# A change to a kernel

A Trainium2 kernel in raw Bass. Each change is traced through the code before it is run; then its result is given, and at the end why.

## The inputs

From the reference program:

~~~python
D_MODEL = 1024
BATCH = 1
SEQ = 512
DEPTH = 2
DEC_BATCH = 8
DEC_SEQ = 16
PAST_LEN = 256
CHUNK = 64
D_CONV = 512
N_CONV_HEADS = 8
CONV_WIDTH = 3
D_POOL = 512
POOL_WINDOWS = (2, 4, 8, 16)
N_POOL_GROUPS = len(POOL_WINDOWS)
POOL_GROUP = D_POOL // N_POOL_GROUPS
POOL_STATE = max(POOL_WINDOWS) - 1
D_MIX = D_CONV + D_POOL
D_IN = 3 * D_CONV + D_POOL
D_FF = 2816
N_MEM = 256
N_XHEADS = 4
XHEAD_DIM = D_MODEL // N_XHEADS
EPS = 1e-6
kernel_name = "hybrid_conv_pool_streaming_encoder_step"
_drawn_inputs = setup_inputs
def setup_inputs(seed: int = 0) -> dict:
    key = jax.random.key(seed)
    ks = jax.random.split(key, 24)
    nrm = lambda k, shape, s: jax.random.normal(k, shape, jnp.float32) * s
    return {
        "x_prompt": nrm(ks[0], (BATCH, SEQ, D_MODEL), 1.0),
        "x_sample": nrm(ks[1], (DEC_BATCH, DEC_SEQ, D_MODEL), 1.0),
        "mem_prompt": nrm(ks[2], (BATCH, N_MEM, D_MODEL), 1.0),
        "cache_mem_k": nrm(ks[3], (DEPTH, DEC_BATCH, N_MEM, N_XHEADS, XHEAD_DIM), 1.0),
        "cache_mem_v": nrm(ks[4], (DEPTH, DEC_BATCH, N_MEM, N_XHEADS, XHEAD_DIM), 1.0),
        "state_conv": nrm(ks[5], (DEPTH, DEC_BATCH, CONV_WIDTH - 1, D_CONV), 1.0),
        "state_pool": nrm(ks[6], (DEPTH, DEC_BATCH, POOL_STATE, D_POOL), 1.0),
        "ffn_norm": 1.0 + nrm(ks[7], (DEPTH, 2, D_MODEL), 0.05),
        "ffn_w_in": nrm(ks[8], (DEPTH, 2, D_MODEL, 2 * D_FF), D_MODEL ** -0.5),
        "ffn_w_out": nrm(ks[9], (DEPTH, 2, D_FF, D_MODEL), D_FF ** -0.5),
        "mix_norm": 1.0 + nrm(ks[10], (DEPTH, D_MODEL), 0.05),
        "mix_w_in": nrm(ks[11], (DEPTH, D_MODEL, D_IN), D_MODEL ** -0.5),
        "conv_w": nrm(ks[12], (DEPTH, CONV_WIDTH, D_CONV), CONV_WIDTH ** -0.5),
        "pool_w": nrm(ks[13], (DEPTH, N_POOL_GROUPS, POOL_GROUP, POOL_GROUP), POOL_GROUP ** -0.5),
        "pool_scale": 1.0 + nrm(ks[14], (DEPTH, D_POOL), 0.05),
        "mix_w_out": nrm(ks[15], (DEPTH, D_MIX, D_MODEL), D_MIX ** -0.5),
        "xattn_norm": 1.0 + nrm(ks[16], (DEPTH, D_MODEL), 0.05),
        "mem_norm": 1.0 + nrm(ks[17], (DEPTH, D_MODEL), 0.05),
        "xattn_wq": nrm(ks[18], (DEPTH, D_MODEL, D_MODEL), D_MODEL ** -0.5),
        "xattn_wkv": nrm(ks[19], (DEPTH, D_MODEL, 2 * D_MODEL), D_MODEL ** -0.5),
        "xattn_wo": nrm(ks[20], (DEPTH, D_MODEL, D_MODEL), D_MODEL ** -0.5),
        "final_norm": 1.0 + nrm(ks[21], (D_MODEL,), 0.05),
    }
def setup_inputs(seed=0):
    import zlib
    import numpy as np
    out = dict(_drawn_inputs(seed))
    spreads = {}
    factors = {'xattn_norm': 8.0}
    for name, (base, spread) in spreads.items():
        noise = np.random.default_rng([zlib.crc32(name.encode()), seed]).standard_normal(out[name].shape)
        drawn = base * np.exp(spread * noise) if base else spread * noise
        out[name] = __import__('jax').numpy.asarray(drawn.astype(out[name].dtype))
    for name, factor in factors.items():
        out[name] = (out[name] * factor).astype(out[name].dtype)
    return out
~~~

## The kernel

This version passes the check below. Parts that the changes do not touch are left out, as marked.

~~~python
import concourse.bass as bass
from concourse import mybir
from contextlib import ExitStack
D = 1024
P = 128
DEPTH = 2
TP, NB, TD = 512, 8, 16
T = TP + NB * TD
HT = T // 2
DC = 512
DFF = 2816
NMEM = 256
# ... lines 13 to 16 left out
KC = D // P
# ... lines 18 to 21 left out
G_FFN, G_NEXT, G_MIX, G_ATT, G_MEM, G_PSCALE, G_CONV = (0, 8), 16, 24, 32, 40, 48, 52
N_FFN = 25
# ... lines 24 to 28 left out
N_MIX = 34
# ... lines 30 to 33 left out
N_ATT = 41
I_FFN = (0, N_FFN + N_MIX + N_ATT)
# ... lines 36 to 49 left out
STEPS = 7
# ... lines 51 to 56 left out
F_B11, F_B21, F_N1, F_B22, F_N2, F_T3, F_T4 = range(7)
# ... lines 58 to 60 left out
def weights_at(h):
    r, strassen = h % H_LAYER, None
    swapped = H_KV <= r < H_WO
    for f in (H_FFN0, H_FFN1):
        if f <= r < f + RING_FFN:
# ... lines 66 to 70 left out
            strassen = r % STEPS if r < n else None
# ... lines 72 to 79 left out
class Counts:
    def __init__(self, eng, sems, settled, settles=False):
        self.settled = settled
        self.eng, self.sems, self.n, self.last, self.settles = eng, sems, {}, None, settles
    def value(self, name, more=0):
        return self.n.get(name, 0) + more
    def take(self, name, n=1):
        self.n[name] = self.n.get(name, 0) + n
        self.eng.wait_ge(self.sems[name], self.value(name))
        if self.settles:
            self.settle()
    def settle(self):
        self.eng.sem_inc(self.settled, 1)
    def note(self, name, n=1):
        self.n[name] = self.n.get(name, 0) + n
    def did(self, name):
        self.note(name)
        self.last = name
    def own(self):
        if self.last:
            self.eng.wait_ge(self.sems[self.last], self.value(self.last))
def program(nc, x_prompt, x_sample, mem_prompt, cache_k, cache_v, state_conv, state_pool, ffn_norm,
# ... lines 102 to 108 left out
    with ctx:
        def sb(name, shape, dt=f32):
            return ctx.enter_context(nc.sbuf_tensor(name, shape, dt))
        xT = sb("xT", [P, KC, T])
        XF = sb("XF", [P, 17920], f32r)
        low = nc.sbuf_base
# ... lines 115 to 118 left out
        F = nc.alloc_sbuf_tensor_at("F", [P, 11392], f32, offset=low - 7680 * 4)
        Mf, mrow3, stage = F[:, 2048:9088], F[:, 9088:10624], F[:, 10624:11392]
# ... lines 121 to 126 stand in the diff
        memT = sb("memT", [P, KC, NMEM])
        sqsum = sb("sqsum", [P, T])
        rstd = sb("rstd", [P, T])
        ident = sb("ident", [P, P])
        onesd = sb("onesd", [P, P])
# ... lines 132 to 139 left out
        tmp = [Mf[:, i * T:(i + 1) * T] for i in range(4)]
        gate, val = tmp[0:2], tmp[2:4]
        sq = [Mf[:, 5632 + i * T:5632 + (i + 1) * T] for i in range(2)]
# ... lines 143 to 148 stand in the diff
        p_ext = [Mf[:, 2580 + i * 776:2580 + i * 776 + PX] for i in range(2)]
        u_ext = [Mf[:, 4132 + i * UX:4132 + (i + 1) * UX] for i in range(2)]
# ... lines 151 to 166 left out
        names = """prod_ready m_copied psum_read sum_made gate_f32 diff_made b12_made q_made t4_made
            x_loaded0 x_loaded1 x_loaded2 x_loaded3 x_loaded4 x_copied mem_copied counts_made mem_loaded rows_loaded misc_loaded consts raw_full0 raw_full1 w_hi w_ready item_ready
            item_done mem_sq mem_ms mem_rstd xn_hi x_sq xn_ready sq_added norm_log rstd_ready gate_silu hid_f32
            hid_hi hid_ready par_ready pw_hi pw_ready part_hi memx_ready exp_done prob_ready nmax_ready nmax_dec mem_scaled settled_sp settled_pool settled_act settled_dve settled_pe stage_free stage_sent
            kv_sent k_sent kv_clear dec_zeroed k_turned k_copied scores_done q_placed dec_exp p_scaled p_turned p_placed
            raw_used o_copied o_turned o_hi o_placed a_step v_step gain_loaded ms_made ms_read y_turned y_made y_sent""".split()
        S = {n: ctx.enter_context(nc.semaphore(n)) for n in names}
        def slot_of(n):
            return (n + N_PRO + sum(n >= k for k in SKIPS)) % 4
        def in_slots(w):
            b = slot_of(I_FFN[w] + 1)
            return (b, (b + 3) % 4), (b + 1) % 4, (b + 2) % 4
        def form(f):
            return XF[:, f * 2560:(f + 1) * 2560].rearrange("p (a k t) -> p a k t", a=2, k=4)
        def value(f, k, n=1):
            o = f * 2560 - 10240 + 1280 + k * HT
            return F[:, o:o + n * HT]
# ... lines 184 to 190 left out
        def bank(s, b, lo=0, hi=512):
            return psum[:, (2 * s + b) * 512 + lo:(2 * s + b) * 512 + hi]
# ... lines 193 to 212 left out
        def turned_output(i):
            return bank(OUT_SLOT, 0).rearrange("p (b c h t) -> p b c h t", b=2, c=2, h=4)[:, :, i, :, 0:16]
        block = ctx.enter_context(nc.Block())
        @block.sync
        def _(sp):
# ... lines 218 to 223 left out
            used = [0, 0]
            ring = [0]
            def load(u, ap, k=KC):
# ... lines 227 to 229 left out
                ring[0] += 2
                used[u] = ring[0]
# ... lines 232 to 237 left out
            def freed(u):
                if used[u]:
                    sp.wait_ge(S["w_ready"], used[u])
                    c.settle()
            def ffn_loads(l, w):
                for g, (k, g0) in enumerate(zip(GROUPS, GSTART)):
                    for i in range(0, k // 2):
                        for u in range(2):
                            freed(u)
                            load_rows(l, w, i * 256 + g0 * P, u)
                        used[0], used[1] = ring[0] + 4, ring[0] + STEPS
                        ring[0] += STEPS
                    for i in range(0, 2):
                        for u in range(2):
                            freed(u)
                            load(u, ffn_w_out[ds(l, 1), w, g0 * P:(g0 + k) * P, ds(i * 512 + u * 256, 256)], k)
# ... lines 254 to 298 left out
        def _(pool):
# ... lines 300 to 304 left out
            nc.gpsimd.memset(onesd[:, :], 1.0 / D).then_inc(S["consts"], 1)
# ... lines 306 to 342 left out
            pool.wait_ge(S["item_done"], done_value(DEPTH - 1, I_FFN[1] + FFN_OUT[2]))
            pool.dma_start(gain_row, final_norm.partition_broadcast(P)).then_inc(S["gain_loaded"], 16)
        @block.scalar
        def _(act):
            c = Counts(act, S, S["settled_act"])
            def split(h):
                strassen, u, half, opens = weights_at(h)
                if strassen and u < 2:
                    c.take(f"raw_full{u}", 32)
                elif strassen and u in (2, 5):
                    c.take("sum_made", 3 if u == 2 else 1)
                elif opens:
                    c.take(f"raw_full{u}", 16)
                c.own()
                nc.scalar.activation(w_half(0, h), raw_half(h), ACT.Copy).then_inc(S["w_hi"], 1)
                c.did("w_hi")
            def hi_part(m, gcol):
                c.own()
                nc.scalar.activation(X[:, 0, m, :], xT[:, m, :], ACT.Copy, scale=parl[:, gcol + m:gcol + m + 1])\
                    .then_inc(S["xn_hi"], 1)
                c.did("xn_hi")
            def square(m, forms=False):
                c.own()
                nc.scalar.activation(sqsum[:, :] if m == 0 else (sq_forms if forms else sq)[m % 2], xT[:, m, :], ACT.Square)\
                    .then_inc(S["x_sq"], 1)
                c.did("x_sq")
            def form_hi(out, in_, scale):
                c.own()
                nc.scalar.activation(out, in_, ACT.Copy, scale=scale).then_inc(S["xn_hi"], 1)
                c.did("xn_hi")
            def gain(gcol, m):
                return parl[:, gcol + m:gcol + m + 1]
            def first_half(k, gcol):
                form_hi(form(F_B11)[:, 0, k, :], xT[:, k, 0:HT], gain(gcol, k))
            def gained(k, gcol):
                c.own()
                nc.scalar.activation(value(F_T3, k), xT[:, k, HT:T], ACT.Copy, scale=gain(gcol, k))\
                    .then_inc(S["b12_made"], 1)
                c.did("b12_made")
# ... lines 382 to 391 stand in the diff
                    gained(m, gcol)
                    difference(m, gcol)
                else:
                    second_half(m - 4, gcol)
            def third_form():
                form_hi(form(F_T3)[:, 0, :, :], value(F_T3, 0, 4).rearrange("p (k t) -> p k t", k=4), 1.0)
            def late_forms(gcol):
                for k in range(4):
                    form_hi(form(F_B22)[:, 0, k, :], xT[:, 4 + k, HT:T], gain(gcol, 4 + k))
            def last_form():
                c.take("t4_made", 4)
                form_hi(form(F_T4)[:, 0, :, :], value(F_T4, 0, 4).rearrange("p (k t) -> p k t", k=4), -1.0)
            def norm_part(m, gcol, forms):
                if forms:
# ... lines 406 to 408 left out
                square(m, forms)
            def rms(n):
                c.take("item_ready")
                act.wait_ge(S["counts_made"], PS + 1)
                c.own()
                nc.scalar.activation(two(rstd[:, :]), tok(slot_of(n)), ACT.Ln, bias=eps).then_inc(S["norm_log"], 1)
                c.did("norm_log")
                c.note("item_done")
                c.own()
                nc.scalar.activation(rstd[:, :], rstd[:, :], ACT.Exp, scale=-0.5).then_inc(S["rstd_ready"], 1)
                c.did("rstd_ready")
            def hidden_hi(out, v):
                c.take("hid_f32")
                c.own()
                nc.scalar.activation(out, v, ACT.Copy).then_inc(S["hid_hi"], 1)
                c.did("hid_hi")
# ... lines 425 to 427 left out
            for i in range(2):
                c.own()
                nc.scalar.activation(Mf[:, 5 * D:6 * D], mem_rows[:, i, :], ACT.Square,
                                     accum_out=small[:, i:i + 1]).then_inc(S["mem_sq"], 1)
                c.did("mem_sq")
            act.wait_ge(S["mem_ms"], 1)
            c.own()
            nc.scalar.activation(small[:, 2:4], small[:, 2:4], ACT.Sqrt).then_inc(S["mem_rstd"], 1)
            c.did("mem_rstd")
            for t in (1, 3):
                act.wait_ge(S["item_ready"], t + 2)
                c.own()
                nc.scalar.activation(xT[:, :, t * P:(t + 1) * P], slot((t + 1) % 4).rearrange("p (k t) -> p k t", k=KC),
                                     ACT.Copy).then_inc(S["x_copied"], 1)
                c.did("x_copied")
            c.note("item_ready", N_PRO)
            c.take("item_done", 4)
            c.note("item_done", 4)
            c.take("par_ready")
# ... lines 447 to 452 stand in the diff
                nc.scalar.activation(memT[:, :, i * P:(i + 1) * P], slot(2 + i).rearrange("p (k t) -> p k t", k=KC),
                                     ACT.Copy).then_inc(S["mem_copied"], 1)
# ... lines 455 to 468 stand in the diff
                    act.wait_ge(S["hid_ready"], before - 4 + seen)
# ... lines 470 to 475 stand in the diff
                nc.scalar.activation(buf[:, 0:HT], buf[:, 0:HT], ACT.Silu, scale=sign).then_inc(S["gate_silu"], 1)
                c.did("gate_silu")
# ... lines 478 to 509 stand in the diff
                split(h + 7)
                result_hi(mid1, 2 * i, 0)
                silu(mid5, -1.0)
                result_hi(mid5, 2 * i + 1, 1)
                c.take("prod_ready")
                split(h + 8)
                silu(mid2)
                c.take("prod_ready")
                if ends:
                    result_hi(mid2, 2 * i, 1)
                    c.take("prod_ready")
                    silu(last_res)
                    split(h + 9)
                    result_hi(last_res, 2 * i + 1, 0)
                    split(h + 10)
                else:
                    split(h + 9)
                    result_hi(mid2, 2 * i, 1)
                    c.take("prod_ready")
                    split(h + 10)
                c.note("hid_ready", 4)
            def update(m, h, gcol=None, more=True, forms=False):
                c.take("item_ready")
                c.take("item_done")
                if gcol is not None:
                    norm_part(m, gcol, forms)
                if more:
                    split(h + 4)
            def mix_rows(l):
                act.wait_ge(S["hid_ready"], c.value("hid_ready"))
# ... lines 540 to 544 left out
                act.dma_start(mrow[0:NB * 2, 2, :], state_conv[ds(l, 1)].rearrange("a b t f -> (a b t) f"))\
                    .then_inc(S["misc_loaded"], 16)
            def ffn(l, w, last=False):
# ... lines 548 to 553 stand in the diff
                    for m in range(KC):
                        c.take("item_ready")
                        c.take("item_done")
                        if g == 2 and last:
                            square(m)
                        elif g == 2:
                            norm_part(m, (G_MIX, G_NEXT)[w], w == 1)
                        if not (g == 2 and last and m >= 4):
                            split(h + m + 4)
                        if g == 2 and w == 0 and m == 0:
# ... lines 564 to 571 stand in the diff
                c.own()
                nc.scalar.activation(pw[:, 0, :, :], mrow[:, 0, :].rearrange("p (g f) -> p g f", g=4), ACT.Copy)\
                    .then_inc(S["pw_hi"], 1)
                c.did("pw_hi")
# ... lines 576 to 578 left out
                for kind, e in MIX_STEPS:
                    c.take("item_ready")
                    if (kind, e) == ("P", 0):
                        rms(I_MIX + 1)
                    n = I_MIX + (M_PW[e] if kind == "W" else 0)
                    if kind == "W":
                        c.own()
                        nc.scalar.activation(two(H[:, 0, 4 + e, :]), tok(slot_of(n)), ACT.Copy,
                                             scale=parl[:, G_PSCALE + e:G_PSCALE + e + 1]).then_inc(S["part_hi"], 1)
                        c.did("part_hi")
# ... lines 589 to 592 left out
                    if kind == "B":
# ... lines 594 to 600 left out
                def mem_hi():
                    for k in range(KC):
                        c.own()
                        nc.scalar.activation(memx[:, 0, k, :], memT[:, k, :], ACT.Copy,
                                             scale=parl[:, G_MEM + k:G_MEM + k + 1]).then_inc(S["part_hi"], 1)
                        c.did("part_hi")
                for m in range(KC):
                    c.take("item_ready")
                    if m == 0:
                        rms(I_ATT)
# ... lines 611 to 613 left out
                    c.own()
                    nc.scalar.activation(H[:, 0, m, :], val[m % 2], ACT.Copy).then_inc(S["hid_hi"], 1)
                    c.did("hid_hi")
                    c.note("hid_ready")
                    split(hl + H_Q + 4 + m)
                def part_hi(out, in_):
                    c.own()
                    nc.scalar.activation(out, in_, ACT.Copy).then_inc(S["part_hi"], 1)
                    c.did("part_hi")
                h = hl + H_KV
                for kind, e in ATT_STEPS:
                    c.take("item_ready")
                    n = dict(K=A_KB, k=A_TK, V=A_VB, S=A_S, T=A_TP, O=A_PV)[kind][e]
                    s = slot_of(I_ATT + n)
                    if kind == "k":
                        part_hi(KTp[:, 0, 2 * e:2 * e + 2, :], bank(s, 0).rearrange("p (c m) -> p c m", c=2))
# ... lines 630 to 657 left out
                def copy_keys(first):
                    for j in range(4):
# ... lines 660 to 664 left out
                        c.did("k_copied")
                def exps():
                    c.take("nmax_dec")
                    for b in range(2):
                        c.own()
                        last = "dec_exp" if b else "a_step"
                        nc.scalar.activation(p_dec[:, b, :], bank(SCORE_SLOT, 0, b * 256, (b + 1) * 256), ACT.Exp,
                                             bias=small[:, 40 + b:41 + b], scale=1.0 / 16,
                                             accum_out=small[:, 42 + b:43 + b]).then_inc(S[last], 1)
                        c.did(last)
                def output_hi(n):
                    c.take("o_turned")
                    for i in range(2):
                        c.own()
# ... lines 679 to 682 left out
                        c.did(last)
# ... lines 684 to 695 left out
                for m in range(KC):
                    update(m, hl + H_WO + m, G_FFN[1], True, True)
                ffn(l, 1, l + 1 == DEPTH)
            act.wait_ge(S["ms_read"], 2)
            c.own()
# ... lines 701 to 707 left out
        def _(dve):
            c = Counts(dve, S, S["settled_dve"])
            TT = nc.vector.tensor_tensor
            def step(name="v_step"):
                c.own()
                c.did(name)
                return S[name]
            def split(h):
                c.take("w_hi")
                s = step("w_ready")
                TT(w_half(1, h), raw_half(h), w_half(0, h).bitcast(f32), ALU.subtract).then_inc(s, 1)
            def weight_sums(h, *which):
                for i in which if weights_at(h)[0] else ():
                    if i < 2:
                        dve.wait_ge(S[f"raw_full{i}"], loads_before(h, i) + 32)
                    out, a, b = ((blocks(wsum), quarter(0, 1), quarter(0, 0)),
                                 (quarter(0, 1), quarter(0, 1), quarter(1, 1)),
                                 (quarter(0, 0), quarter(0, 0), quarter(0, 1)),
# ... lines 726 to 734 stand in the diff
                s = step("xn_ready")
                nc.vector.scalar_tensor_tensor(out=X[:, 1, m, :], in0=xT[:, m, :],
# ... lines 737 to 739 left out
            def add_square(m, forms=False):
                c.take("x_sq")
                if m:
                    s = step("sq_added")
                    TT(sqsum[:, :], sqsum[:, :], (sq_forms if forms else sq)[m % 2], ALU.add).then_inc(s, 1)
            def form_lo(f, k, in_, scale):
                c.take("xn_hi")
                s = step("xn_ready")
                hi = form(f)[:, 0, k, :].bitcast(f32)
                nc.vector.scalar_tensor_tensor(out=form(f)[:, 1, k, :], in0=in_, scalar=scale, in1=hi, op0=ALU.mult,
                                               op1=ALU.subtract).then_inc(s, 1)
            def gain(gcol, m):
                return parl[:, gcol + m:gcol + m + 1]
            def first_half(k, gcol):
                form_lo(F_B11, k, xT[:, k, 0:HT], gain(gcol, k))
            def differ(k):
                s = step("diff_made")
# ... lines 757 to 763 stand in the diff
                nc.vector.scalar_tensor_tensor(out=value(F_T3, k), in0=xT[:, m, HT:T], scalar=gain(gcol, m),
                                               in1=value(F_T3, k), op0=ALU.mult, op1=ALU.subtract).then_inc(s, 1)
# ... lines 766 to 773 stand in the diff
                    first_half(m, gcol)
                    difference(m, gcol)
                else:
                    second_half(m - 4, gcol)
            def third_form():
                c.take("xn_hi")
                s = step("xn_ready")
                TT(form(F_T3)[:, 1, :, :], value(F_T3, 0, 4).rearrange("p (k t) -> p k t", k=4),
                   form(F_T3)[:, 0, :, :].bitcast(f32), ALU.subtract).then_inc(s, 1)
            def late_forms(gcol):
                for k in range(4):
                    form_lo(F_B22, k, xT[:, 4 + k, HT:T], gain(gcol, 4 + k))
            def last_values(gcol):
                for k in range(4):
                    s = step("t4_made")
                    nc.vector.scalar_tensor_tensor(out=value(F_T4, k), in0=xT[:, 4 + k, 0:HT],
                                                   scalar=gain(gcol, 4 + k), in1=value(F_T4, k), op0=ALU.mult,
                                                   op1=ALU.subtract).then_inc(s, 1)
            def last_form():
                c.take("xn_hi")
                s = step("xn_ready")
                nc.vector.scalar_tensor_tensor(out=form(F_T4)[:, 1, :, :],
                                               in0=value(F_T4, 0, 4).rearrange("p (k t) -> p k t", k=4), scalar=-1.0,
                                               in1=form(F_T4)[:, 0, :, :].bitcast(f32), op0=ALU.mult,
                                               op1=ALU.subtract).then_inc(s, 1)
            def lo_part(m, gcol, forms):
                if forms:
# ... lines 801 to 803 left out
                add_square(m, forms)
            def scaled(out, n):
                s = step("item_done")
                TT(two(out), tok(slot_of(n)), two(rstd[:, :]), ALU.mult).then_inc(s, 1)
# ... lines 808 to 818 left out
            nc.vector.tensor_copy(par[:, :], bank(0, 0, 0, N_PAR)).then_inc(s, 1)
            def layer_gains(l):
                s = step()
                nc.vector.tensor_copy(parl[:, 0:G_MIX], par[:, ds(l * 2 * KC, 3 * KC)]).then_inc(s, 1)
                for g, r in zip((G_MIX, G_ATT, G_MEM), range(R_GAINS, R_PSCALE, 2 * KC)):
                    s = step()
                    nc.vector.tensor_copy(parl[:, g:g + KC], par[:, ds(l * KC + r, KC)]).then_inc(s, 1)
                s = step()
                nc.vector.tensor_copy(parl[:, G_PSCALE:G_CONV], par[:, ds(l * 4 + R_PSCALE, 4)]).then_inc(s, 1)
                s = step("par_ready")
                nc.vector.tensor_copy(parl[:, G_CONV:], par[:, ds(l * 12 + R_CONV, 12)]).then_inc(s, 1)
            layer_gains(0)
            for t in range(5):
# ... lines 832 to 835 left out
                nc.vector.tensor_copy(xT[:, :, t * P:(t + 1) * P],
                                      slot((t + 1) % 4).rearrange("p (k t) -> p k t", k=KC)).then_inc(s, 1)
            dve.wait_ge(S["x_copied"], 2)
            c.own()
            dve.sem_inc(S["item_done"], 2)
            c.note("item_done", 2)
# ... lines 842 to 862 stand in the diff
                c.take("item_ready", taken)
                c.take("rstd_ready")
                c.own()
                dve.sem_inc(S["item_done"], 1)
                c.note("item_done")
            def combine(buf, s_, prod, mid):
                dve.wait_ge(S["prod_ready"], prod)
                dve.wait_ge(S["m_copied"], mid)
                s = step("psum_read")
                TT(two(buf), tok(s_), two(buf), ALU.add).then_inc(s, 1)
            def normed(buf, t, both):
                s = step("gate_f32")
                r = rstd[:, t * HT:(t + 1) * HT]
                if both:
                    TT(two(buf), two(buf), r.unsqueeze(1).broadcast_to([P, 2, HT]), ALU.mult).then_inc(s, 1)
                else:
                    TT(buf[:, 0:HT], buf[:, 0:HT], r, ALU.mult).then_inc(s, 1)
            def gated_up(buf, v, sign):
                c.take("gate_silu")
                s = step("hid_f32")
                nc.vector.scalar_tensor_tensor(out=buf[:, HT:T], in0=v, scalar=sign, in1=buf[:, 0:HT], op0=ALU.mult,
                                               op1=ALU.mult).then_inc(s, 1)
            def result_lo(buf, chunk, t):
                c.take("hid_hi")
                s = step("hid_ready")
                TT(H[:, 1, chunk, t * HT:(t + 1) * HT], buf[:, HT:T],
                   H[:, 0, chunk, t * HT:(t + 1) * HT].bitcast(f32), ALU.subtract).then_inc(s, 1)
            pairs_done = [0]
            def last_normed(A, both):
                dve.wait_ge(S["prod_ready"], STEPS * pairs_done[0])
                s = step("gate_f32")
                if both:
                    nc.vector.scalar_tensor_tensor(out=two(last_res), in0=tok(A), scalar=-1.0,
                                                   in1=rstd[:, 0:HT].unsqueeze(1).broadcast_to([P, 2, HT]),
                                                   op0=ALU.mult, op1=ALU.mult).then_inc(s, 1)
                else:
                    nc.vector.scalar_tensor_tensor(out=last_res[:, 0:HT], in0=bank(A, 0, 0, HT), scalar=-1.0,
                                                   in1=rstd[:, 0:HT], op0=ALU.mult, op1=ALU.mult).then_inc(s, 1)
            def last_gated(A, both):
                if both:
                    gated_up(last_res, last_res[:, HT:T], 1.0)
                else:
# ... lines 905 to 924 stand in the diff
                    if i:
                        last_normed(before, both)
                    normed(mid1, 0, both)
                    split(h + 4)
                    if i:
                        last_gated(before, both)
                    split(h + 5)
# ... lines 932 to 938 stand in the diff
                normed(mid5, 1, both)
                split(h + 7)
                combine(mid2, C, STEPS * n + 6, 3 * n + 2)
                weight_sums(h + 7, 1)
                gated_up(mid5, mid5[:, HT:T], -1.0)
                normed(mid2, 1, both)
                weight_sums(h + 7, 2)
                split(h + 8)
                gated_up(mid2, mid2[:, HT:T], 1.0)
                pairs_done[0] += 1
                if ends:
                    result_lo(mid5, 2 * i + 1, 1)
                    last_normed(A, both)
                    result_lo(mid2, 2 * i, 1)
                    last_gated(A, both)
                    split(h + 9)
                    result_lo(last_res, 2 * i + 1, 0)
                    split(h + 10)
                else:
                    split(h + 9)
                    result_lo(mid5, 2 * i + 1, 1)
                    weight_sums(h + 7, 3)
                    split(h + 10)
                    result_lo(mid2, 2 * i, 1)
            def update(m, n, h, scale, gcol=None, more=True, forms=False):
                c.take("item_ready")
                s = step("item_done")
                x = two(xT[:, m, :])
                nc.vector.scalar_tensor_tensor(out=x, in0=tok(slot_of(n)), scalar=scale, in1=x, op0=ALU.mult,
                                               op1=ALU.add).then_inc(s, 1)
# ... lines 969 to 975 stand in the diff
                s = step()
                nc.vector.scalar_tensor_tensor(out=xT[:, m, :], in0=last_res, scalar=0.5, in1=xT[:, m, :],
                                               op0=ALU.mult, op1=ALU.add).then_inc(s, 1)
                split_sums(h + 4, m)
            def ffn(l, w, last=False):
                h = l * H_LAYER + (H_FFN0, H_FFN1)[w]
                A, B, C = in_slots(w)
                for g, k in enumerate(GROUPS):
                    for i in range(0, k // 2):
                        pair(w, i, A, B, C, h, g == 0 and i == 0, g == 2, 2 * i + 2 == k)
                        h += STEPS
                    n = I_FFN[w] + FFN_OUT[g]
                    for m in range(KC):
                        if g < 2:
                            scaled_update(m, n + m, h + m)
                        elif last:
                            update(m, n + m, h + m, 0.5, None, False)
                            add_square(m)
                            if m < 4:
                                split(h + m + 4)
                        else:
# ... lines 997 to 1004 stand in the diff
                c.take("pw_hi")
                s = step("pw_ready")
# ... lines 1007 to 1010 left out
                nc.vector.tensor_copy(Mf[:, 5448:5928], bank(slot_of(I), 0, 0, 480)).then_inc(s, 1)
                s = step("item_done")
                nc.vector.tensor_copy(Mf[:, 5928:5992], bank(slot_of(I), 1, 0, 64)).then_inc(s, 1)
# ... lines 1014 to 1018 left out
                def pooled(e):
# ... lines 1020 to 1023 left out
                    s_ = slot_of(n)
                    s = step()
                    TT(p[:, PS:PS + HT], bank(s_, 0, 0, HT), r[:, 0:HT], ALU.mult).then_inc(s, 1)
                    s = step()
                    TT(p[:, PS + HT:PS + TP], bank(s_, 1, 0, TP - HT), r[:, HT:TP], ALU.mult).then_inc(s, 1)
                    s = step("item_done")
                    TT(samples(p, PS + TP, PS + 16)[:, :, PS:], samples(bank(s_, 1), TP - HT, 16),
# ... lines 1031 to 1054 left out
                def state_rows(n, rows):
                    c.take("stage_free")
                    s_ = slot_of(n)
                    s = step()
                    r = 4 * (rows + 16)
                    nc.vector.tensor_copy(stage[0:r, 0:2, :], two(bank(s_, 0))[0:r]).then_inc(s, 1)
                    s = step("item_done")
                    nc.vector.tensor_copy(stage[0:16, 2, :], bank(s_, 1, 0, 256)[0:16, :]).then_inc(s, 1)
# ... lines 1063 to 1203 left out
                def maxima():
                    c.take("scores_done", 4)
                    s = step()
                    nc.vector.tensor_reduce(small[:, 46:48], two(bank(SCORE_SLOT, 0)), axis=AX.X, op=ALU.max).then_inc(s, 1)
# ... lines 1208 to 1218 left out
                def place_probabilities():
                    c.take("p_turned")
                    s = step("p_placed")
                    nc.vector.tensor_copy(Mf[:, 512:1024], bank(SCORE_SLOT, 1)).then_inc(s, 1)
# ... lines 1223 to 1229 left out
                def copy_output():
                    c.take("raw_used", 2)
                    s = step("o_copied")
                    nc.vector.tensor_copy(o_dec, bank(OUT_SLOT, 1)).then_inc(s, 1)
# ... lines 1234 to 1257 left out
            nc.vector.tensor_scalar(small[:, 0:5], bank(3, 0, 0, 5), EPS, None, ALU.add).then_inc(s, 1)
# ... lines 1259 to 1269 left out
        def _(pe):
            c = Counts(pe, S, S["settled_pe"])
            mm = nc.tensor.matmul
# ... lines 1273 to 1294 left out
            def norm_sum(s):
                for b in range(2):
                    last = mm(bank(s, b, 0, HT), onesd[:, :], sqsum[:, b * HT:(b + 1) * HT], start=True, stop=True)
# ... lines 1298 to 1305 left out
            def chunk_ready(name):
                at = {}
                def ready(k):
                    at.setdefault(k, c.value(name, k + 1))
                    pe.wait_ge(S[name], at[k])
                return ready
            pe.wait_ge(S["consts"], 3)
            pe.wait_ge(S["rows_loaded"], 16 * PARAM_LOADS)
            turn(bank(0, 0, 0, N_PAR), mrow[0:N_PAR, 0, 0:P], N_PAR).then_inc(S["item_ready"], 1)
# ... lines 1315 to 1330 left out
            def stage_first(n, h):
                c.take("item_done", 1)
                xn = chunk_ready("xn_ready")
                token_item(n + 1, h, X[:, :, :, :], ready=xn)
                c.note("xn_ready", KC)
                norm_item(n)
            def four(n, h, moving, K=KC, ready=None):
                for m in range(4):
                    token_item(n + m, h + m, moving, K, ready if m == 0 else None)
            pairs_done = [0]
            def product(s, h, out, start, ready=None):
                c.take("w_ready")
                for k in range(4):
                    if ready:
                        pe.wait_ge(S["xn_ready"], ready(k))
                    for n, (a, b) in enumerate(((0, 0), (0, 1), (1, 0))):
                        for e in range(2):
                            last = mm(bank(out, e, 0, HT), w_half(a, h)[:, e * 4 + k, :], form(FORMS[s])[:, b, k, :],
                                      start=(start and k == 0 and n == 0), stop=(k == 3 and n == 2),
                                      skip_group_check=not start)
                last.then_inc(S["prod_ready"], 1)
            def pair(w, i, A, B, C, h, first):
                n, v = pairs_done[0], c.value("xn_ready")
                pairs_done[0] += 1
                ready = (lambda k: v + 2 * k + 1, lambda k: v + 9 + 2 * k, lambda k: v + 10 + 2 * k,
# ... lines 1356 to 1362 stand in the diff
                    c.take("item_done")
                else:
                    pe.wait_ge(S["hid_ready"], c.value("hid_ready") - 4)
                product(0, h, A, True, ready[0])
                if i == 0:
                    c.take("item_done")
                else:
                    pe.wait_ge(S["psum_read"], 3 * n - 2)
# ... lines 1371 to 1383 stand in the diff
                product(5, h + 5, C, False, ready[5])
                pe.wait_ge(S["psum_read"], 3 * n + 2)
                product(6, h + 6, A, False, ready[6])
                c.note("hid_ready", 4)
                if first:
                    c.note("xn_ready", N_FORM)
            def ffn(l, w):
                h = l * H_LAYER + (H_FFN0, H_FFN1)[w]
                A, B, C = in_slots(w)
                c.take("item_done")
                for g, k in enumerate(GROUPS):
                    hid = c.value("hid_ready")
                    for i in range(0, k // 2):
                        pair(w, i, A[i % 2], B, C, h, g == 0 and i == 0)
                        h += STEPS
                    n = I_FFN[w] + FFN_OUT[g]
                    def part(m, q0, q1):
                        for q in range(q0, q1):
                            pe.wait_ge(S["hid_ready"], hid + 4 * (q // 2) + 3 + q % 2)
                            last = three_passes([bank(slot_of(n + m), b, 0, HT) for b in range(2)], q, k,
# ... lines 1404 to 1406 left out
                    if g < 2:
                        pe.wait_ge(S["hid_ready"], c.value("hid_ready") - 4)
# ... lines 1409 to 1421 left out
            for l in range(0, DEPTH):
# ... lines 1423 to 1427 left out
                s = slot_of(I)
                for g in range(4):
                    turn(bank(s, 0, g * 120, (g + 1) * 120), mrow[0:120, 1, g * P:(g + 1) * P], 120)
                for g in range(4):
                    last = turn(bank(s, 1, g * 16, (g + 1) * 16), mrow[0:16, 2, g * P:(g + 1) * P], 16)
                last.then_inc(S["item_ready"], 1)
                c.note("item_ready")
                def state_item(n, ext, n0, after):
                    c.take("item_done")
                    pe.wait_ge(S[after[0]], after[1])
                    s = slot_of(n)
                    r = 4 * (n0 + 16)
                    for j in range(2):
                        for i in range(2):
                            turn(bank(s, 0, i * 256 + j * P, i * 256 + (j + 1) * P)[0:r],
# ... lines 1443 to 1670 left out
~~~

## The check

Each version is built for the chip and then run in the instruction-level simulator with its race detector on. The run must end, and the outputs must be finite and agree with the reference within bounds. A version can fail by a data race, a semaphore race, a deadlock, NaN or inf, wrong values, a read of memory that it has not written, or a refusal by the build. The simulator fills memory that was never written with NaN and refuses most reads of bytes that still belong to an earlier tile.

## Change 1, to the kernel above

~~~diff
--- before.py
+++ after.py
@@ -121,6 +121,7 @@
         mrow = mrow3.rearrange("p (a d) -> p a d", a=3)
         stage = stage.rearrange("p (a d) -> p a d", a=3)
         H = sb("H", [P, 2, KC, T], f32r)
+        HS = nc.alloc_sbuf_tensor_at("HS", [P, 2 * KC * T], f32, offset=nc.sbuf_base - 2 * KC * T * 4)
         Hf = H[:, :, :, :].bitcast(f32)
         raw = sb("raw", [P, 2, 2048])
         W = sb("W", [P, 2, 4, 1024], f32r)
@@ -143,6 +144,7 @@
         mid1, mid2 = sq
         wsum, mid5, last_res = mrow3[:, 0:1024], F[:, 10112:10752], F[:, 10752:11392]
         sq_forms = [last_res, mid2]
+        sq_held = [HS[:, (m + 4 + 4 * (m // 4)) * T:(m + 5 + 4 * (m // 4)) * T] for m in range(KC)]
         diff = [mid5[:, 0:HT], mid5[:, HT:T]]
         PX = PS + TP + NB * (PS + 16)
         UX = 2 + TP + NB * 18
@@ -382,10 +384,14 @@
             def difference(k, gcol):
                 c.take("diff_made")
                 form_hi(form(F_N1)[:, 0, k, :], diff[k % 2], gain(gcol, k))
-            def second_half(k, gcol):
+            def second_value(k, gcol):
                 form_hi(form(F_B21)[:, 0, k, :], xT[:, 4 + k, 0:HT], gain(gcol, 4 + k))
+            def negated(k):
                 c.take("q_made")
                 form_hi(form(F_N2)[:, 0, k, :], value(F_T4, k), -1.0)
+            def second_half(k, gcol):
+                second_value(k, gcol)
+                negated(k)
             def forms_of(m, gcol):
                 if m < 4:
                     first_half(m, gcol)
@@ -447,6 +453,9 @@
             for k in range(4):
                 first_half(k, G_FFN[0])
             split(0)
+            for k in range(4):
+                second_value(k, G_FFN[0])
+            split(1)
             act.wait_ge(S["item_ready"], N_PRO)
             for i in range(2):
                 c.own()
@@ -455,14 +464,10 @@
                 c.did("mem_copied")
             for k in range(4):
                 gained(k, G_FFN[0])
-            for k in range(4):
-                second_half(k, G_FFN[0])
-                if k == 1:
-                    split(1)
-            split(2)
-            for k in range(4):
-                difference(k, G_FFN[0])
-            split(3)
+            def held_square(m):
+                c.own()
+                nc.scalar.activation(sq_held[m], xT[:, m, :], ACT.Square).then_inc(S["x_sq"], 1)
+                c.did("x_sq")
             def middle(out, s, seen):
                 before = c.value("hid_ready")
                 if before:
@@ -470,6 +475,16 @@
                 c.own()
                 nc.scalar.activation(two(out), tok(s), ACT.Copy).then_inc(S["m_copied"], 1)
                 c.did("m_copied")
+            c.take("prod_ready")
+            middle(mid1, in_slots(0)[0][0], 1)
+            split(2)
+            for k in range(4):
+                negated(k)
+                held_square(k)
+            split(3)
+            for k in range(4):
+                difference(k, G_FFN[0])
+                held_square(4 + k)
             def silu(buf, sign=1.0):
                 c.take("gate_f32")
                 c.own()
@@ -478,32 +493,43 @@
             def result_hi(buf, chunk, t):
                 hidden_hi(H[:, 0, chunk, t * HT:(t + 1) * HT], buf[:, HT:T])
             def pair(l, w, i, A, C, h, first, ends):
-                c.take("prod_ready")
-                middle(mid1, A, 1)
-                split(h + 4)
-                if first:
+                gcol = G_NEXT if l and not w else G_FFN[w]
+                begins = first and l + w == 0
+                if begins:
+                    c.take("prod_ready", 2)
+                    middle(mid2, A, 3)
+                    split(h + 4)
                     third_form()
+                    split(h + 5)
                     late_forms(G_FFN[w])
-                if first and l + w == 0:
-                    for m in range(KC):
-                        if m >= 3:
-                            act.wait_ge(S["sq_added"], m - 2)
-                        square(m, True)
-                c.take("prod_ready")
-                split(h + 5)
-                if first:
+                    c.take("prod_ready")
+                    middle(mid5, C, 2)
+                    rms(I_FFN[w])
                     last_form()
-                if i:
-                    silu(last_res)
-                c.take("prod_ready")
-                split(h + 6)
-                if first:
-                    act.wait_ge(S["sq_added"], 7 * (4 * l + 3 * w + 1))
-                middle(mid2, A, 3)
-                c.take("prod_ready")
-                middle(mid5, C, 2)
-                if first:
-                    rms(I_FFN[w])
+                    split(h + 6)
+                    c.take("prod_ready")
+                else:
+                    c.take("prod_ready")
+                    middle(mid1, A, 1)
+                    split(h + 4)
+                    if first:
+                        third_form()
+                        late_forms(gcol)
+                    c.take("prod_ready")
+                    split(h + 5)
+                    if first:
+                        last_form()
+                    if i:
+                        silu(last_res)
+                    c.take("prod_ready")
+                    split(h + 6)
+                    if first:
+                        act.wait_ge(S["sq_added"], 7 * (4 * l + 3 * w))
+                    middle(mid2, A, 3)
+                    c.take("prod_ready")
+                    middle(mid5, C, 2)
+                    if first:
+                        rms(I_FFN[w])
                 silu(mid1)
                 if i:
                     result_hi(last_res, 2 * i - 1, 0)
@@ -548,6 +574,8 @@
                 h = l * H_LAYER + (H_FFN0, H_FFN1)[w]
                 A, B, C = in_slots(w)
                 for g, k in enumerate(GROUPS):
+                    if g == 1 and l and not w:
+                        c.take("par_ready")
                     for i in range(0, k // 2):
                         pair(l, w, i, A[i % 2], C, h, g == 0 and i == 0, 2 * i + 2 == k)
                         h += STEPS
@@ -564,8 +592,6 @@
                             mix_rows(l)
                     h += KC
             for l in range(0, DEPTH):
-                if l:
-                    c.take("par_ready")
                 ffn(l, 0)
                 hl = l * H_LAYER
                 c.take("misc_loaded", 48)
@@ -726,9 +752,9 @@
                                  (quarter(1, 0), quarter(1, 0), quarter(0, 0)))[i]
                     s = step("sum_made")
                     TT(out, a, b, ALU.add).then_inc(s, 1)
-            def split_sums(h, m):
+            def split_sums(h, m, last=False):
                 split(h)
-                if 3 <= m < 7:
+                if 3 <= m < (6 if last else 7):
                     weight_sums(h + 4 - m, m - 3)
             def lo_only(m, gcol):
                 c.take("xn_hi")
@@ -757,7 +783,11 @@
                 TT(diff[k % 2], xT[:, k, 0:HT], xT[:, k, HT:T], ALU.subtract).then_inc(s, 1)
             def difference(k, gcol):
                 form_lo(F_N1, k, diff[k % 2], gain(gcol, k))
-            def second_half(k, gcol):
+            def second_value(k, gcol):
+                form_lo(F_B21, k, xT[:, 4 + k, 0:HT], gain(gcol, 4 + k))
+            def negated(k):
+                form_lo(F_N2, k, value(F_T4, k), -1.0)
+            def mixed_values(k, gcol):
                 m = 4 + k
                 c.take("b12_made")
                 s = step()
@@ -766,8 +796,10 @@
                 s = step("q_made")
                 nc.vector.scalar_tensor_tensor(out=value(F_T4, k), in0=xT[:, k, 0:HT], scalar=gain(gcol, k),
                                                in1=value(F_T3, k), op0=ALU.mult, op1=ALU.add).then_inc(s, 1)
-                form_lo(F_B21, k, xT[:, m, 0:HT], gain(gcol, m))
-                form_lo(F_N2, k, value(F_T4, k), -1.0)
+            def second_half(k, gcol):
+                mixed_values(k, gcol)
+                second_value(k, gcol)
+                negated(k)
             def forms_of(m, gcol):
                 if m < 4:
                     differ(m)
@@ -842,21 +874,30 @@
             for k in range(4):
                 first_half(k, G_FFN[0])
             split(0)
-            weight_sums(0, 0, 1, 2)
+            weight_sums(0, 0)
+            for k in range(4):
+                second_value(k, G_FFN[0])
+            split(1)
+            weight_sums(0, 1, 2)
             dve.wait_ge(S["mem_copied"], 2)
             c.own()
             dve.sem_inc(S["item_done"], 2)
             c.note("item_done", 2)
+            mixed_values(0, G_FFN[0])
+            for k in range(1, 4):
+                mixed_values(k, G_FFN[0])
+                negated(k - 1)
+                if k == 1:
+                    split(2)
+            differ(0)
+            differ(1)
+            negated(3)
+            split(3)
             for k in range(4):
-                second_half(k, G_FFN[0])
-                if k == 1:
-                    split(1)
-            split(2)
-            for k in range(4):
-                differ(k)
                 difference(k, G_FFN[0])
-            weight_sums(0, 3)
-            split(3)
+                if k < 2:
+                    differ(k + 2)
+            c.note("x_sq", KC)
             dve.wait_ge(S["counts_made"], PS)
             c.n["item_ready"] = N_PRO
             def first_item(taken=2):
@@ -905,20 +946,33 @@
                     gated_up(last_res, bank(A, 1, 0, HT), -1.0)
             def pair(w, i, A, B, C, h, first, both, ends):
                 n = pairs_done[0]
+                gcol = G_NEXT if n and not w else G_FFN[w]
                 A, before = A[i % 2], A[(i + 1) % 2]
-                if first:
+                if first and n == 0:
                     split(h + 4)
                     third_form()
+                    weight_sums(h, 3)
+                    split(h + 5)
                     late_forms(G_FFN[w])
                     last_values(G_FFN[w])
-                if first and n == 0:
-                    for m in range(KC):
-                        add_square(m, True)
-                combine(mid1, B, STEPS * n + 2, 3 * n + 1)
-                if first:
+                    combine(mid1, B, STEPS * n + 2, 3 * n + 1)
+                    last_form()
+                    combine(mid5, A, STEPS * n + 5, 3 * n + 3)
+                    split(h + 6)
+                    first_item(1)
+                    normed(mid1, 0, both)
+                elif first:
+                    weight_sums(h, 3)
+                    split(h + 4)
+                    third_form()
+                    late_forms(gcol)
+                    last_values(gcol)
+                    combine(mid1, B, STEPS * n + 2, 3 * n + 1)
                     split(h + 5)
                     last_form()
                     split(h + 6)
+                    if gcol == G_NEXT:
+                        layer_gains(1)
                     first_item(1)
                     normed(mid1, 0, both)
                 else:
@@ -932,7 +986,8 @@
                     split(h + 6)
                 weight_sums(h + 7, 0)
                 gated_up(mid1, mid1[:, HT:T], 1.0)
-                combine(mid5, A, STEPS * n + 5, 3 * n + 3)
+                if n:
+                    combine(mid5, A, STEPS * n + 5, 3 * n + 3)
                 if i:
                     result_lo(last_res, 2 * i - 1, 0)
                 result_lo(mid1, 2 * i, 0)
@@ -969,7 +1024,7 @@
                 if gcol is not None:
                     lo_part(m, gcol, forms)
                 if more:
-                    split_sums(h + 4, m)
+                    split_sums(h + 4, m, forms)
             def scaled_update(m, n, h):
                 c.take("item_ready")
                 scaled(last_res, n)
@@ -997,8 +1052,6 @@
                             update(m, n + m, h + m, 0.5, (G_MIX, G_NEXT)[w], True, w == 1)
                     h += KC
             for l in range(0, DEPTH):
-                if l:
-                    layer_gains(l)
                 ffn(l, 0)
                 hl = l * H_LAYER
                 I = I_MIX
@@ -1356,7 +1409,7 @@
                          lambda k: v + 2 * k + 2, lambda k: v + 17, lambda k: v + 18 + k,
                          lambda k: v + N_FORM)
                 if n == 0:
-                    ready = (lambda k: k + 1, lambda k: 5 + 2 * k, lambda k: 6 + 2 * k, lambda k: 13 + k) + ready[4:]
+                    ready = tuple((lambda k, r=r: r + k) for r in (1, 5, 9, 13)) + ready[4:]
                 if not first:
                     ready = (None,) * STEPS
                 if i < 2:
@@ -1371,13 +1424,21 @@
                 product(1, h + 1, B, True, ready[1])
                 pe.wait_ge(S["m_copied"], 3 * n + 1)
                 product(2, h + 2, A, False, ready[2])
-                if first:
+                if first and n:
                     norm_item(I_FFN[w])
                 if i == 0:
                     c.take("item_done")
                 else:
                     pe.wait_ge(S["psum_read"], 3 * n)
                 product(3, h + 3, C, True, ready[3])
+                if n == 0:
+                    pe.wait_ge(S["x_sq"], KC)
+                    for b in range(2):
+                        for m in range(KC):
+                            last = mm(bank(slot_of(I_FFN[w]), b, 0, HT), onesd[:, :],
+                                      sq_held[m][:, b * HT:(b + 1) * HT], start=(m == 0), stop=(m == KC - 1))
+                    last.then_inc(S["item_ready"], 1)
+                    c.note("item_ready")
                 pe.wait_ge(S["m_copied"], 3 * n + 2)
                 product(4, h + 4, A, False, ready[4])
                 pe.wait_ge(S["m_copied"], 3 * n + 3)
~~~

### Trace

1. Hunks in order.
   - HS: an f32 alias ending at `nc.sbuf_base`, 2·8·640·4 = 40960 bytes; `sq_held` gives eight T-wide slices of it.
   - ACT: `second_half` is split into `second_value` and `negated`.
   - ACT prologue: new order, `held_square`, one `c.take("prod_ready")` and `middle(mid1, ...)` before `split(2)`.
   - ACT `pair`: a `begins` branch; the other branch keeps the old order; the `sq_added` bound loses its +1.
   - ACT `par_ready` and DVE `layer_gains(1)` move into the FFN.
   - DVE: `split_sums` gets `last`; `mixed_values` is split off; prologue and first `pair` are reordered; `c.note("x_sq", KC)`.
   - PE: `ready` for n == 0 becomes r + k; the first norm becomes 16 matmuls on `sq_held` after product 3.

2. HS placement. H is [P,2,8,640] at 4 bytes, 40960 bytes per partition, and is the tensor allocated just before, so HS covers H. Slices: m = 0 gives index 4, m = 3 gives 7, m = 4 gives 12, m = 7 gives 15: chunks 4..7 of both halves. Could PE read one unwritten? `pe.wait_ge(S["x_sq"], KC)` needs all eight `held_square` increments, so no. Hidden writes into chunks 4..7 come in pairs i = 2 and 3, after ACT and DVE have taken the norm's `item_ready`. Closed by those takes.

3. Form order. ACT increments `xn_hi` for B11 ×4, B21 ×4, N2 ×4, N1 ×4, T3, B22 ×4, T4. DVE consumes first_half 0..3, second_value 0..3, negated 0, 1, 2, 3, difference 0..3, third, late ×4, last: the same order. `xn_ready` is then 1-4, 5-8, 9-12, 13-16, 17, 18-21, 22. PE waits r + k with r bound by default argument: 1, 5, 9, 13, then the old 17, 18+k, N_FORM. These match.

4. `diff` has two buffers. `differ(0)`, `differ(1)`, then `difference(0)` followed by `differ(2)`. `difference(0)` takes `xn_hi`, so ACT has read diff[0] before it is rewritten, and `step` waits for DVE's own read. ACT's `middle(mid5, C, 2)` overwrites it only after product 3, which waits `xn_ready` 16. Closed.

5. The norm's PSUM slot. With b = slot_of(I+1), the code gives A = (b, b+3), B = b+1, C = b+2. The norm uses bank pair `slot_of(I_FFN[w])`, free before product 0 in the old order as well; it is now written later, after more `item_done` takes. The matmuls are f32 by f32 like `norm_sum`, with start at m = 0 and stop at m = 7 per bank. `sq_added` bounds: seven fewer in all, and 7·(4l+3w) counts exactly the earlier norms. Closed.

6. Is `prod_ready` on ACT still counted correctly? `take` does `self.n[name] = self.n.get(name, 0) + n` and waits for that total. Only `last.then_inc(S["prod_ready"], 1)` in `product` raises it: seven per pair.
   - Old pair: takes before `middle(mid1)`, before `split(h + 5)`, before `split(h + 6)`, before `middle(mid5)` = 4. After `silu(mid1)`: one after `result_hi(mid5, ...)`, one after `silu(mid2)`, one in either arm of `if ends` = 3. Total 7.
   - New ordinary pair: the same 4 + 3 = 7.
   - New first pair: 1 in the prologue, `c.take("prod_ready", 2)` → 3, the take before `middle(mid5, C, 2)` → 4, the take after `split(h + 6)` → 5. The common tail adds 3 → 8.
   So the first pair takes 8 for 7 products, and ACT stays one ahead from then on. All lines of the tail are printed, and no line subtracts one.

7. Does the surplus hang in pair 0? Take 5 needs product 4: `m_copied` ≥ 2, weights h+4 and T3 are issued already. Take 6 needs product 5: `m_copied` ≥ 3 and B22 are there. Take 7 needs product 6: `psum_read` ≥ 2 comes from DVE's combines of mid1 and mid5, and `last_form` and `split(h + 6)` are issued. Take 8 needs the first product of pair 1: weights h+7 were split already, and `c.take("item_done")` is met by `first_item`. `split(h + 10)` comes after but that product does not need it. Pair 0 passes.

8. A middle pair, n = 1: takes run 9..15. Take 9 needs product 1 of the pair, whose weights are split and which does not need this pair's `m_copied`. Take 10 needs product 2, which needs `m_copied` ≥ 4: `middle(mid1)` precedes it. Take 12 needs product 4, behind `m_copied` ≥ 5: `middle(mid2, A, 3)` precedes it. Take 15 needs product 0 of the next pair, whose weights h+7 are ready and whose hid waits concern earlier pairs. Later pairs inside a group get through in the same manner, one product late.

9. The last pair of group 0, with `ends` true. Let N be the number of pairs in the group. The take after `silu(mid2)` reaches 7N, satisfied by the last product. Next come `result_hi(mid2, 2 * i, 1)` and `c.take("prod_ready")`, which now waits for 7N + 1. Only after it come `silu(last_res)` and `result_hi(last_res, 2 * i + 1, 0)`. Who makes product 7N + 1? PE, in the first pair of group 1, after the output items of group 0. The first two of those call `part`, which waits `hid + 4 * (q // 2) + 3 + q % 2`; for q = k−1 this is all 4N of the group's `hid_ready`. The last of them is DVE's `result_lo(last_res, ...)`, which first takes the `hid_hi` that ACT has not issued.

10. Can the cycle open? PE runs its stream in order, and the group loop puts the outputs before the next `pair`. Lines 1409 to 1421 are left out, but every chunk q of the group has to enter the products for correct output, and group 1's pair is a later iteration of the printed loop. ACT's queue is strict FIFO by the Trainium skill's PSUM page, so nothing behind the wait can overtake it. ACT waits for PE, PE for DVE, DVE for ACT.

11. Remaining places. `weight_sums(0, 3)` now follows `split(4)`, but only u = 5 waits for that sum and ACT's `split(5)` still takes it. `second_value` now writes form B21 before the N_PRO wait; where `mem_rows` lies is in left-out lines, so nothing rests on it. The surplus take only makes waits stricter, so it adds no race.

12. Weighing: the off-by-one in ACT's `prod_ready` count holds on every schedule and closes a cycle at the end of the first group. No earlier fault was found in the printed lines. The forecast is a hang there.

Verdict before the run: it deadlocks (chance of passing: 4 in 100).

### Result

The version failed with a data race.

~~~text
RaceCondition: Single-core race (core 0)
READ(raw) without proper synchronization with prior op WRITE(raw) that updates raw_full0 to 48, but this READ only waited on raw_full0 >= 32. The prior op is SDMA packets on HWDGE queue of SP (qSPDynamicHW) engines 0,1,2,3,4,5,6,7,8,9,10,11,12,13,14,15 (#10 on engine 0).
Prior Instruction I-67 :  SP DMACopy out=[dt.float32@raw_set:[[4096, 128], [256, 4], [1, 256]]] in=[dt.float32@in_ffn_w_in_set+256:[[5632, 128], [720896, 4], [1, 256]]] queue=qSPDynamicHW mode=Copy oob_is_err=True cce_op=AluOpType.bypass single_packet=False ant_dge_precooked=True  update:S[raw_full0]+=16
Current Instruction I-5713 : DVE TensorTensor wait:S[xn_ready]>=17 out=[dt.float32@raw_set+2048:[[4096, 128], [256, 8], [1, 128]]] in=[dt.float32@raw_set+2048:[[4096, 128], [256, 8], [1, 128]], dt.float32@raw_set:[[4096, 128], [256, 8], [1, 128]]] op=AluOpType.add  update:S[sum_made]++1
~~~

## Trying a fix

DVE's third weight sum reads `raw` unit 0 at offset 0 after waiting for two loads (`raw_full0` 32), while SP's third load, raising it to 48, may already be overwriting it. `ffn_loads` frees unit 0 at `ring[0] + 4`, that is after `split(3)`. The change moved `weight_sums(0, 3)` behind `split(4)`; step 11 checked only its consumer. The same slip stands in the `elif first` arm: `split_sums` skips the sum at m = 6, and the fourth split follows at m = 7. Sum 3 must precede the fourth split; a later release would instead delay every load of unit 0. Step 6's surplus also holds: eight `prod_ready` takes for seven products, hence step 9's hang. The take after `split(h + 6)` guards nothing, since `split(h + 7)` needs four products, already taken.

~~~diff
--- before.py
+++ after.py
@@ -508,5 +508,4 @@
                     last_form()
                     split(h + 6)
-                    c.take("prod_ready")
                 else:
                     c.take("prod_ready")
@@ -754,4 +753,6 @@
                     TT(out, a, b, ALU.add).then_inc(s, 1)
             def split_sums(h, m, last=False):
+                if last and m == 7:
+                    weight_sums(h - 3, 3)
                 split(h)
                 if 3 <= m < (6 if last else 7):
@@ -893,4 +894,5 @@
             differ(1)
             negated(3)
+            weight_sums(0, 3)
             split(3)
             for k in range(4):
@@ -952,5 +954,4 @@
                     split(h + 4)
                     third_form()
-                    weight_sums(h, 3)
                     split(h + 5)
                     late_forms(G_FFN[w])
@@ -963,5 +964,4 @@
                     normed(mid1, 0, both)
                 elif first:
-                    weight_sums(h, 3)
                     split(h + 4)
                     third_form()
~~~

Sum 3 now finishes before the fourth `w_ready` of its pair, because `step` waits for DVE's preceding operation; SP's release therefore covers its read. It still follows the third split, as in the old order, and `sum_made` keeps four increments per pair. ACT's first pair returns to 1 + 2 + 1 + 3 = 7 takes. The remaining risk is a fault later than the reported race, in the moved gains or the held squares' left-out neighbours. A pass is likelier than not. Chance of passing: 77 in 100.

The patched version failed with a data race.

~~~text
RaceCondition: Single-core race (core 0)
READ(F_49) without proper synchronization with prior op WRITE(F_49) which is Activation instruction #71, but this READ is only synchronized with Activation instructions through #70.
Prior Instruction I-1237 : ACT Activation wait:S[w_hi]>=11 out=[dt.float32@F_49_set+7680:[[11392, 128], [1, 640]]] in=[dt.float32@psum_set:[[4096, 128], [512, 2], [1, 320]], 0, 1, 0] func=ActivationFunctionType.Copy  update:S[m_copied]++1
Current Instruction I-5808 : DVE TensorTensor wait:S[gate_f32]>=4 out=[dt.float32@F_49_set+7680:[[11392, 128], [1, 320]]] in=[dt.float32@F_49_set+7680:[[11392, 128], [1, 320]], dt.float32@rstd_set:[[640, 128], [1, 320]]] op=AluOpType.mult  update:S[gate_f32]++1
~~~

### A second try, on top of the first

The races on `raw` no longer show; another fault that the first stop hid now does. In pair 1 ACT's `middle(mid1, A, 1)` writes `mid1`, F column 7680, and raises `m_copied`; DVE's `normed(mid1, 0, both)` rewrites it under a wait on its own `gate_f32` 4 only. The old `combine(mid1, B, STEPS * n + 2, 3 * n + 1)` stood before `if first:` and served every pair. The change moved it into the two first-pair branches and left the ordinary `else` without one. There `normed` loses the `m_copied` wait, B is never added, and `psum_read` rises twice instead of thrice per pair. The call has to return at the head of `else`. `combine(mid5, ...)` is kept by `if n:` and `combine(mid2, ...)` is common, so neither needs mending.

~~~diff
--- before.py
+++ after.py
@@ -977,4 +977,5 @@
                     normed(mid1, 0, both)
                 else:
+                    combine(mid1, B, STEPS * n + 2, 3 * n + 1)
                     if i:
                         last_normed(before, both)
~~~

The restored call waits for `prod_ready` 7n + 2 and `m_copied` 3n + 1 before touching `mid1`, and brings `psum_read` back to three per pair, which PE's waits 3n - 2, 3n and 3n + 2 assume. ACT reaches that copy without needing this step, so no cycle forms; ordinary pairs regain their old order. Later first pairs and the move of `layer_gains(1)` have not yet been run; a fault there is the remaining risk, though their counts match. Chance of passing: 83 in 100.

The patched version passed the check.

The pass bears out the last patch: `combine` restores the data and the wait, so it cures the fault. Nothing was run on a chip. The sums before the fourth split and the removed take were not tested alone; the sum's place behind the fourth split is given up in both arms. That `split(h + 7)` needs four products rests on `w_half`, which is left out; the four slots in the shape of `W` and the takes of the old order agree with it. Two slips: "third weight sum" is the fourth, index 3; "delay every load" fails, since a later bound could be confined to `g == 0 and i == 0`.

## Why change 1 failed

A reload gate must count past the last reader: `freed` waits only for `used[u]`, set to `ring[0] + 4` in `ffn_loads`. Before the change the sum stood ahead of the split that opens this gate. A chip would be harmed, since the DMA can replace the first pair's weights before they are added. The second rule: a shared call moved into branches must reach every branch that needs it; it once stood above them.

The trace in hindsight. Step 11 went wrong. It saw that "`weight_sums(0, 3)` now follows `split(4)`" and closed it with "only u = 5 waits for that sum". That checks the consumer of the sum, not the overwriter of its operand. The printed `ring[0] + 4` and `sp.wait_ge(S["w_ready"], used[u])` would have shown the gap.

The recount in step 6 stands: eight takes for seven products. The patched version removes the surplus take, but the race comes in the first pair, and the hang was not run.

Step 8 missed the lost `combine(mid1, ...)`; step 7 holds for pair 0. With three pairs in a group, PE at n = 2 waits for `psum_read` 6 while 5 are made; the next increment needs product 4, which follows that wait. Step 8's "Later pairs inside a group get through" is thus false there. If group 0 has a third pair, PE stops in it, so the hang that steps 9 and 12 place at the end of that group would not be reached.

Step 5 has the right bound but the wrong reason: 7·(4l+3w) does not count only earlier norms. It leaves out the first norm, which no longer raises `sq_added`, and includes the pair's own norm, whose squares use `mid2` through `sq_forms`.

To carry over. When a read of a loaded buffer moves later in an engine's order, recount the semaphore value at which the loading queue may refill that buffer, as well as who consumes the result. When a common line is moved into branches, check every branch for it.
